# Transformer trunk with differential attention, gated MLP and sixteen-expert routing

A Trainium2 kernel in raw Bass, and a series of changes to it. Each change is traced through the code, then its result is given.

The kernel streams weight chunks through three `raw` slots. The scalar engine rounds each chunk into `w_hi`, the vector engine writes the remainder into `w_lo`, and the tensor engine multiplies both parts. Attention runs over NU = 40 units (8 heads of 5 token tiles): scores go to banks 0 to 3, the scalar engine takes `Exp`, the vector engine combines the two softmaxes, and the result is transposed through banks 4 and 5 and weighed into banks 6 and 7. The sixteen experts each take 24 weight chunks, and their outputs are scattered through bank 7 and added to `yacc`. The engines run separate instruction streams, ordered only by counting semaphores such as `tr_done`, `tr_ev`, `pv_done`, `o_ev`, `used` and `sc2_ev`.

## The inputs

The reference program's inputs, by name, type and shape:

~~~text
x_prompt: float32 [1, 128, 1024]
x_sample: float32 [1, 512, 1024]
cache_k: float32 [1, 1, 256, 8, 2, 64]
cache_v: float32 [1, 1, 256, 8, 128]
c: float32 [1, 1024]
c_ctx: float32 [1024]
w_ada: float32 [1, 1024, 6144]
b_ada: float32 [1, 6144]
norm1_g: float32 [1, 1024]
norm2_g: float32 [1, 1024]
w_in: float32 [1, 1024, 7168]
q_norm_g: float32 [1, 64]
k_norm_g: float32 [1, 64]
lambda_q1: float32 [1, 64]
lambda_k1: float32 [1, 64]
lambda_q2: float32 [1, 64]
lambda_k2: float32 [1, 64]
subln_g: float32 [1, 128]
gmlp_ln_g: float32 [1, 1024]
gmlp_ln_b: float32 [1, 1024]
w_spatial: float32 [1, 8, 128, 128]
b_spatial: float32 [1, 8, 128]
w_out: float32 [1, 1024, 1024]
w_router: float32 [1, 1024, 16]
w_gate_e: float32 [1, 16, 1024, 2048]
w_up_e: float32 [1, 16, 1024, 2048]
w_down_e: float32 [1, 16, 2048, 1024]
~~~

## The kernel

This version passes the check below. Parts that the changes do not touch are left out, as marked.

~~~python
from contextlib import ExitStack
import numpy as np
import concourse.bass as bass
from concourse import mybir
F32 = mybir.dt.float32
F32R = mybir.dt.float32r
U32 = mybir.dt.uint32
ALU = mybir.AluOpType
ACT = mybir.ActivationFunctionType
AX = mybir.AxisListType
P = 128
D = 1024
KT = D // P
LAT = 512
CTX = 128
NL = LAT // P
NT = NL + CTX // P
TOK = LAT + CTX
PAST = 256
NPAST = PAST // P
H = 8
HD = 64
VD = 128
G = 8
E = 16
FE = 2048
CAP_L = 2 * LAT // E
CAP_C = 2 * CTX // E
CAP = CAP_L + CAP_C
GRID_W = 64
EPS = 1e-6
LAMBDA_INIT = 0.8 - 0.6
CW = 512
CK = 4
NRAW = 3
NSPLIT = 4
BLOCKS = ([("ada", a) for a in range(4)]
          + [("k", 0), ("k", 1), ("q", 0), ("q", 1), ("v", 0), ("ada", 4), ("v", 1), ("ada", 5),
             ("zv", 0), ("ada", 6), ("zv", 1), ("ada", 7), ("ga", 0), ("ada", 8), ("ga", 1), ("ada", 9),
             ("zu", 0), ("ada", 10), ("zu", 1), ("ada", 11), ("gb", 0), ("gb", 1), ("wo", 0), ("wo", 1)])
COLUMN = {"q": 0, "k": 2, "v": 4, "zu": 6, "zv": 8, "ga": 10, "gb": 12}
NB = len(BLOCKS)
FIRST_WO = NB - 2
PRE = 2 * NB
EC = 24
GATES = [4, 5, 10, 11]
VEC = {0: 0, 1: 0, 2: 1, 3: 1, 6: 2, 7: 2, 8: 3, 9: 3}
SPATIAL_AFTER = BLOCKS.index(("ada", 8))
def is_in(kind):
    return kind in COLUMN
def piece_plan():
    plan = [("xt", i, "dve") for i in range(2 * NT)]
    for b, (kind, j) in enumerate(BLOCKS[:FIRST_WO]):
        if is_in(kind):
            plan += [(b, t, "act") for t in range(NT)]
        if b == SPATIAL_AFTER:
            plan += [("sp", i, "dve") for i in range(2 * NT)]
    return plan
PIECES = piece_plan()
PIECE_AT = {(a, i): n for n, (a, i, _) in enumerate(PIECES)}
RING = 6
def emptied_before(n, who):
    return sum(1 for p in PIECES[:n] if p[2] == who)
STAGED = [(b, t) for b, (kind, _) in enumerate(BLOCKS) if kind in ("v", "ga", "zu", "gb") for t in range(NT)]
STAGE_AT = {s: n for n, s in enumerate(STAGED)}
NSTAGE = 3
def stores_of(n):
    b, t = STAGED[n]
    kind = BLOCKS[b][0]
    return (2 if kind == "v" and t == NL else 1) if kind in ("v", "ga") else 0
def stage_stored(n):
    return 16 * sum(stores_of(m) for m in range(n % NSTAGE, n + 1, NSTAGE))
def multiplied(n):
    return sum(1 for m in range(n + 1) if stores_of(m) == 0)
NU = H * NT
def unit_keys(u):
    return (0, NPAST + NL) if u % NT < NL else (NPAST + NL, 1)
def transposed_plan():
    def of_head(h):
        return [("qk", h, i, 4) for i in range(0, 12, 4)]
    def of_unit(u):
        n = unit_keys(u)[1]
        return [("a", u, i, min(4, n - i)) for i in range(0, n, 4)]
    plan = of_head(0)
    for u in range(NU):
        if u >= 1:
            plan += of_unit(u - 1)
        if u % NT == 2 and u // NT + 1 < H:
            plan += of_head(u // NT + 1)
    return plan + of_unit(NU - 1)
TRANSPOSED = transposed_plan()
def transposed_upto(what, which):
    return max(n for n, p in enumerate(TRANSPOSED) if p[:2] == (what, which)) + 1
HT_STEP = {5: 0, 9: 1, 13: 2, 17: 3}
N_P2 = 2 * NT + 2 * NT + 3 * NT + NT + 2 + 3 * KT
def constants():
# ... lines 97 to 99 left out
    col = np.tile(np.arange(GRID_W, dtype=np.float32), LAT // GRID_W)[:, None] * inv
# ... lines 101 to 109 left out
    tokens = np.tile(np.arange(TOK, dtype=np.float32)[None], (P, 1))
    hilo = np.zeros((P, 2), np.float32)
    hilo[:4] = np.tile(np.eye(2, dtype=np.float32), (2, 1))
# ... lines 113 to 117 left out
def trunk_program(nc, A, O_y, O_ys, O_k, O_v):
    def scratch(name, shape):
        return nc.dram_tensor(name, shape, F32, kind="Internal").ap()
# ... lines 121 to 138 left out
    def tiles(d):
        return d.rearrange("(t p) n -> p t n", p=P)
    def chunk_source(n):
        kind, j = BLOCKS[n // 2]
        w = {"ada": w_ada, "wo": w_out}.get(kind, w_in)
        c = (COLUMN.get(kind, 0) + j) * CW
        r = (n % 2) * CK * P
        return w[r:r + CK * P, c:c + CW].rearrange("(k p) n -> p k n", p=P)
    def expert_source(e, i):
        if i < 16:
            w, fb, half = (w_gate, w_up)[i // 2 % 2], i // 4, i % 2
            return w[e, :, half * CK:half * CK + CK, fb * CW:fb * CW + CW] if isinstance(e, int) else \
                w[bass.ds(e, 1), :, half * CK:half * CK + CK, fb * CW:fb * CW + CW].rearrange("e p k n -> p (e k) n")
        half, q = (i - 16) // 4, (i - 16) % 4
        return w_down[e, :, q * CK:q * CK + CK, half * CW:half * CW + CW] if isinstance(e, int) else \
            w_down[bass.ds(e, 1), :, q * CK:q * CK + CK, half * CW:half * CW + CW].rearrange("e p k n -> p (e k) n")
# ... lines 155 to 157 left out
    def place(name, shape, dt=F32, offset=None):
        size = 4 * int(np.prod(shape[1:]))
        o = at[0] if offset is None else offset
        assert o + size <= end, (name, o + size - end)
        if offset is None:
            at[0] += (size + 31) // 32 * 32
        return nc.alloc_sbuf_tensor_at(name, list(shape), dt, offset=o)
# ... lines 165 to 167 left out
    MID = at[0]
    h_hi = place("h_hi", [P, KT, TOK], F32R)
    h_lo = place("h_lo", [P, KT, TOK], F32R)
    LOW = at[0]
# ... lines 172 to 188 left out
    KEEP = at[0]
# ... lines 190 to 202 left out
    WORK = at[0]
# ... lines 204 to 218 left out
    qT = place("qT", [P, 2, TOK])
    kT = place("kT", [P, 2, PAST + TOK])
    assert at[0] <= LOW
    NK = PAST + LAT
    at[0] = WORK
    o_t = place("o_t", [P, NT, D])
    p_0 = place("p_0", [P, 2, NK])
    p_1 = place("p_1", [P, 2, NK])
    aT = place("aT", [P, 2, NK])
    nbias = place("nbias", [P, 2, 2])
    rsum = place("rsum", [P, 2, 2])
    rinv = place("rinv", [P, 2])
    m_hi = place("m_hi", [P, KT, TOK], F32R, offset=MID)
    m_lo = place("m_lo", [P, KT, TOK], F32R, offset=MID + 4 * KT * TOK)
    at[0] = WORK + 4 * NT * D
    x2 = place("x2", [P, NT, D])
    gate1 = place("gate1", [P, 2, D])
    at[0] = KEEP
# ... lines 237 to 254 left out
    XE = at[0]
# ... lines 256 to 275 left out
    bank_all = nc.alloc_psum_tensor("banks", [P, 8, CW], F32)
    def bank(i):
        return bank_all[:, i, :]
    with ctx:
        def sem(name):
            return ctx.enter_context(nc.semaphore(name))
# ... lines 282 to 314 left out
        def raw_count(n):
            return 16 * (n // NRAW + 1)
        def wait_read(eng, n):
            b = n // 2
            kind, j = BLOCKS[b]
            if kind == "ada":
                eng.wait_ge(ada_done, j + 1)
            elif kind == "wo":
                eng.wait_ge(p2_done, 2 * NT + NT * (j + 1))
            else:
                eng.wait_ge(piece_done, PIECE_AT[b, NT - 1] + 1)
        @block.sync
        def _(sp):
            def load(n):
                if n >= NRAW:
                    sp.wait_ge(lo_done, n - NRAW + 1)
                src = chunk_source(n) if n < PRE else expert_source(0, n - PRE)
                sp.dma_start(raw[:, n % NRAW], src).then_inc(raw_in[n % NRAW], 16)
# ... lines 333 to 355 left out
            def gate_store(g):
                a = GATES[g]
                sp.wait_ge(conv_ev, a + 1)
                sp.dma_start(gate_d[:, g // 2, (g % 2) * CW:(g % 2 + 1) * CW], grow[:, g % 2, :]).then_inc(grow_out[g % 2], 16)
# ... lines 360 to 406 left out
            def load_head(h):
                p = h % 2
                if h == 0:
                    sp.wait_ge(piece_done, len(PIECES))
                if h >= 2:
                    sp.wait_ge(pv_done, NT * (h - 1))
                c = slice(h * P, h * P + P)
                sp.dma_start(q_h[:, p], tiles(q_d)[:, :, c]).then_inc(qkv_in[p], 16)
                sp.dma_start(k_h[:, p, 0:NPAST], ck[:, :, h, :]).then_inc(qkv_in[p], 16)
                sp.dma_start(k_h[:, p, NPAST:], tiles(k_d)[:, :, c]).then_inc(qkv_in[p], 16)
                sp.dma_start(v_h[:, p, 0:NPAST], cv[:, :, h, :]).then_inc(qkv_in[p], 16)
                sp.dma_start(v_h[:, p, NPAST:], tiles(v_d)[:, :, c]).then_inc(qkv_in[p], 16)
            for h in range(H):
                load_head(h)
            sp.wait_ge(o_ev, NU)
            sp.dma_start(x2[:, 0:NL, :], x_l).then_inc(x2_in, 16)
            sp.dma_start(x2[:, NL:NT, :], x_c).then_inc(x2_in, 16)
# ... lines 424 to 436 left out
            sp.dma_start(idx_b[:, :, :].rearrange("p e c -> p (e c)"),
                         idx_d.rearrange("e c -> (e c)").unsqueeze(0).broadcast_to([P, E * CAP])).then_inc(idxb_in, 16)
            sp.dma_start(tokens[:, :], A["tokens"]).then_inc(tok_in, 16)
            def expert_loads(e, last):
                for i in range(EC):
                    j = i + NRAW
                    if j >= EC and last:
                        continue
                    slot = (PRE + j) % NRAW
                    src = expert_source(e, j) if j < EC else expert_source(e + 1, j - EC)
                    if not last:
                        sp.lower_val(src.offset * 4)
                    sp.wait_ge(lo_done, e * EC + (PRE + i + 1))
                    sp.dma_start(raw[:, slot], src).then_inc(raw_in[slot], 16)
            with sp.Fori(0, E - 1) as e:
                expert_loads(e, False)
            expert_loads(E - 1, True)
            sp.wait_ge(sc2_done, 2 * NT * E)
            sp.wait_ge(x2_out, 16 * NT)
# ... lines 456 to 464 left out
        def _(act):
            def hi(n):
                act.wait_ge(raw_in[n % NRAW], raw_count(n))
                if n >= NSPLIT:
                    wait_read(act, n - NSPLIT)
                nc.scalar.activation(w_hi[:, n % NSPLIT], raw[:, n % NRAW], ACT.Copy).then_inc(hi_done, 1)
            def ahead(b):
                hi(2 * b + 2)
                hi(2 * b + 3)
            def take_root(n, width):
                act.wait_ge(var_ready, n + 1)
                nc.scalar.activation(root[:, 0:width], var[:, 0:width], ACT.Sqrt).then_inc(root_done, 1)
# ... lines 477 to 481 left out
            for t in range(NT):
                if t >= 1:
                    act.wait_ge(ssum_ready, t)
                nc.scalar.activation(x_junk[:, :], x_in[:, t, :], ACT.Square, accum_out=newton[:, t:t + 1]).then_inc(ssum_ready, 1)
            take_root(0, NT)
            act.wait_ge(lam_e, 1)
            nc.scalar.activation(lam[:, 2:4], lam[:, 0:2], ACT.Exp).then_inc(lam_x, 1)
            roots = [1]
            qk_pending = []
# ... lines 491 to 548 left out
            seen = [0]
            def copy_out(want):
                while seen[0] < want:
                    n = seen[0]
                    what, which, first, k = TRANSPOSED[n]
                    act.wait_ge(tr_done, n + 1)
                    ps = bank(4 + n % 2)
                    if what == "a":
                        if which >= 2 and first == 0:
                            act.wait_ge(pv_done, which - 1)
                        out = aT[:, which % 2, first * P:(first + k) * P]
                        nc.scalar.activation(out, ps[:, 0:k * P], ACT.Copy).then_inc(tr_ev, 1)
                    elif first < 4:
                        nc.scalar.activation(qT[:, which % 2, 0:4 * P], ps[:, 0:4 * P], ACT.Copy).then_inc(tr_ev, 1)
                    elif first < 8:
                        nc.scalar.activation(qT[:, which % 2, 4 * P:5 * P], ps[:, 0:P], ACT.Copy)
                        nc.scalar.activation(kT[:, which % 2, 0:3 * P], ps[:, P:4 * P], ACT.Copy).then_inc(tr_ev, 1)
                    else:
                        nc.scalar.activation(kT[:, which % 2, 3 * P:7 * P], ps[:, 0:4 * P], ACT.Copy).then_inc(tr_ev, 1)
                    seen[0] += 1
            copy_out(transposed_upto("qk", 0))
            for u in range(NU):
                nk = unit_keys(u)[1] * P
                for s in range(2):
                    act.wait_ge(nb_done[s], u + 1)
                    if u >= 2 and s == 0:
                        act.wait_ge(tr_done, transposed_upto("a", u - 2))
                    if u == 0 and s == 0:
                        act.wait_ge(ob_out, 32)
                    out = (p_0, p_1)[s][:, u % 2, 0:nk]
                    nc.scalar.activation(out, bank_all[:, 2 * s:2 * s + 2, :].rearrange("p a n -> p (a n)")[:, 0:nk], ACT.Exp,
                                         bias=nbias[:, u % 2, s:s + 1], scale=HD ** -0.5,
                                         accum_out=rsum[:, u % 2, s:s + 1]).then_inc(exp_done[s], 1)
                if u >= 1:
                    copy_out(transposed_upto("a", u - 1))
                if u % NT == 2 and u // NT + 1 < H:
                    copy_out(transposed_upto("qk", u // NT + 1))
            copy_out(len(TRANSPOSED))
            for t in range(NT):
                act.wait_ge(o_ev, NU)
                if t >= 1:
                    act.wait_ge(merged, t)
# ... lines 591 to 593 left out
            for p in range(2 * NT):
                t, half = p // 2, p % 2
                act.wait_ge(p2_done, p + 1)
                nc.scalar.activation(m_hi[:, 4 * half:4 * half + 4, t * P:(t + 1) * P],
                                     bank(p % RING).rearrange("p (k t) -> p k t", k=4), ACT.Copy).then_inc(mhi_ready, 1)
            hi(2 * FIRST_WO + 4)
            hi(2 * FIRST_WO + 5)
            for t in range(NT):
                act.wait_ge(x2_ready, t + 1)
                nc.scalar.activation(p_sq[:, :], x2[:, t, :], ACT.Square, accum_out=newton[:, 8 + t:9 + t]).then_inc(x2_sq, 1)
                take_root(roots[0], 1)
                roots[0] += 1
            hi(2 * FIRST_WO + 6)
            for t in range(NT):
                act.wait_ge(xn2_ready, t + 1)
                nc.scalar.activation(xn_hi[:, t, :], xn[t % 2][:, :], ACT.Copy).then_inc(xnhi_ready, 1)
            for t in range(NT):
                act.wait_ge(lgb_ready, t + 1)
                nc.scalar.activation(lg[:, t, :], lg[:, t, :], ACT.Exp, bias=rst[:, t, 0:1], scale=1.0,
                                     accum_out=rst[:, t, 1:2]).then_inc(lge_ready, 1)
            act.wait_ge(p2_ev, N_P2)
            def expert(e, first, last):
                for i in range(EC):
                    j = i + NRAW
                    if not (last and j >= EC):
                        act.wait_ge(raw_in[(PRE + j) % NRAW], e * (16 * EC // NRAW) + 16 * ((PRE + j) // NRAW + 1))
                        if first and j < NSPLIT:
                            wait_read(act, PRE + j - NSPLIT)
                        else:
                            act.wait_ge(used, e * EC + (j - NSPLIT + 1))
                        nc.scalar.activation(w_hi[:, j % NSPLIT], raw[:, (PRE + j) % NRAW], ACT.Copy).then_inc(hi_done, 1)
                    if i < 16 and i % 4 == 2:
                        fb = i // 4
                        act.wait_ge(used, e * EC + (i))
                        if not first or fb >= 2:
                            act.wait_ge(hid_ready, e * 4 + (fb - 1))
                        nc.scalar.activation(sg[:, fb % 2, :], bank(fb % 2 * 2)[0:CAP, :], ACT.Silu).then_inc(sg_ready, 1)
                    fb = HT_STEP.get(i)
                    if fb is not None:
                        act.wait_ge(ht_done, e * 4 + (fb + 1))
                        nc.scalar.activation(hT_hi[:, 4 * fb:4 * fb + 4, :], bank(6)[:, 0:4 * CAP].rearrange("p (k c) -> p k c", k=4),
                                             ACT.Copy).then_inc(hth_ready, 1)
                    if i in (20, 23):
                        half = int(i == 23)
                        act.wait_ge(used, e * EC + (20 + 4 * half))
                        nc.scalar.activation(ye_hi[:, half * CW:(half + 1) * CW], bank(4 + half)[0:CAP, :],
                                             ACT.Copy).then_inc(yeh_ready, 1)
            expert(0, True, False)
            with act.Fori(1, E - 1) as e:
                expert(e, False, False)
            expert(E - 1, False, True)
        @block.vector
        def _(dve):
            chain = [0]
            def link(ins):
                chain[0] += 1
                ins.then_inc(dv, 1)
                dve.wait_ge(dv, chain[0])
            def lo(n):
                dve.wait_ge(hi_done, n + 1)
                nc.vector.tensor_tensor(w_lo[:, n % NSPLIT], raw[:, n % NRAW], w_hi[:, n % NSPLIT], ALU.subtract).then_inc(lo_done, 1)
            def ahead(b):
                lo(2 * b + 2)
                lo(2 * b + 3)
            rooted = [0]
            def ask_root(ins):
                ins.then_inc(var_ready, 1)
            def finish_root(width, signal=None):
                rooted[0] += 1
                dve.wait_ge(root_done, rooted[0])
# ... lines 664 to 678 left out
            link(nc.vector.tensor_copy(cond[:, :, 0:2], sc))
            nc.vector.tensor_tensor(cond[:, :, 2:4], sc, cond[:, :, 0:2], ALU.subtract).then_inc(cond_ready, 1)
            lo(0)
            lo(1)
# ... lines 683 to 708 left out
            def conv(a):
                dve.wait_ge(conv_done, a + 1)
                if a in GATES:
                    g = GATES.index(a)
                    if g >= 2:
                        dve.wait_ge(grow_out[g % 2], 16)
                    nc.vector.tensor_copy(grow[:, g % 2, :], bank(7)[0:2, :]).then_inc(conv_ev, 1)
                else:
                    nc.vector.tensor_copy(mcol[:, VEC[a], 4 * (a % 2):4 * (a % 2) + 4, :].rearrange("p k c -> p (k c)"),
                                          bank(7)[:, 0:8]).then_inc(conv_ev, 1)
                dve.wait_ge(conv_ev, a + 1)
            def amplitude(out, vec, first):
                g = cols[:, first:first + KT].unsqueeze(2).broadcast_to([P, KT, 2])
                link(nc.vector.scalar_tensor_tensor(out=out[:, :, :], in0=mcol[:, vec, :, :], scalar=1.0, in1=g,
                                                    op0=ALU.add, op1=ALU.mult))
            def modulated(out, ps, k, n, amp, shift):
                v = ps.rearrange("p (k t) -> p k t", k=n)
                o = out.rearrange("p (k t) -> p k t", k=n)
                link(nc.vector.tensor_tensor(o, v, amp.unsqueeze(2).broadcast_to([P, n, P]), ALU.mult))
                return nc.vector.tensor_tensor(o, o, shift.unsqueeze(2).broadcast_to([P, n, P]), ALU.add)
            pending = []
            i_qk = [0]
            def qk_first():
                n = pending[0]
                dve.wait_ge(ev_act, emptied_before(PIECE_AT[n, NT - 1] + 1, "act"))
                nc.vector.tensor_reduce(var[:, 0:8 * NT], qk_sq[:, :, :].rearrange("p t (s d) -> p (t s) d", d=HD), axis=AX.X,
                                        op=ALU.add).then_inc(sq_free, 1)
                dve.wait_ge(sq_free, i_qk[0] + 1)
                nc.vector.tensor_scalar(var[:, 0:8 * NT], var[:, 0:8 * NT], 1.0 / HD, EPS, ALU.mult, ALU.add).then_inc(var_ready, 1)
# ... lines 738 to 753 left out
            for b in range(FIRST_WO):
# ... lines 755 to 780 left out
                if kind == "ga" and j == 0:
                    for t in range(NT):
                        last = nc.vector.bn_aggr(mv[:, t, :], bstat[:, t, :, :].rearrange("p a s -> p (a s)"))
                    link(last)
                    nc.vector.tensor_scalar(var[:, 0:NT], mv[:, :, 1], EPS, None, ALU.add).then_inc(var_ready, 1)
                    dve.wait_ge(var_ready, rooted[0] + 1)
                    finish_root(NT)
# ... lines 788 to 813 left out
                        bias = cols[:, 32 + 4 * half:36 + 4 * half].unsqueeze(2).broadcast_to([P, 4, P])
                        nc.vector.tensor_tensor(w, bank(n % RING).rearrange("p (g c) -> p g c", c=P), bias, ALU.add).then_inc(ev_dve, 1)
                    dve.wait_ge(ev_dve, emptied_before(PIECE_AT["sp", 2 * NT - 1] + 1, "dve"))
            ahead(FIRST_WO)
            amplitude(amp2, 3, 24)
            def combine(u):
                p, nk = u % 2, unit_keys(u)[1] * P
                dve.wait_ge(exp_done[0], u + 1)
                dve.wait_ge(exp_done[1], u + 1)
                link(nc.vector.reciprocal(rinv[:, :], rsum[:, p, :]))
                link(nc.vector.tensor_tensor(rinv[:, 1:2], rinv[:, 1:2], lam[:, 5:6], ALU.mult))
                link(nc.vector.tensor_scalar(p_1[:, p, 0:nk], p_1[:, p, 0:nk], rinv[:, 1:2], None, ALU.mult))
                nc.vector.scalar_tensor_tensor(out=p_0[:, p, 0:nk], in0=p_0[:, p, 0:nk], scalar=rinv[:, 0:1], in1=p_1[:, p, 0:nk],
                                               op0=ALU.mult, op1=ALU.subtract).then_inc(a_done, 1)
            def o_out(u):
                h, t = u // NT, u % NT
                dve.wait_ge(pv_done, u + 1)
                if u == 0:
                    dve.wait_ge(ob_out, 32)
                nc.vector.tensor_copy(o_t[:, t, h * P:(h + 1) * P], bank(6 + u % 2)[:, 0:P]).then_inc(o_ev, 1)
            for u in range(NU):
                nk = unit_keys(u)[1] * P
                for s in range(2):
# ... lines 837 to 839 left out
                    nb = nbias[:, u % 2, s:s + 1]
                    src = bank_all[:, 2 * s:2 * s + 2, :].rearrange("p a n -> p (a n)")[:, 0:nk]
                    link(nc.vector.tensor_reduce(nb, src, axis=AX.X, op=ALU.max))
                    nc.vector.tensor_scalar(nb, nb, -HD ** -0.5, None, ALU.mult).then_inc(nb_done[s], 1)
                if u >= 1:
                    combine(u - 1)
                if u >= 2:
                    o_out(u - 2)
            combine(NU - 1)
            o_out(NU - 2)
            o_out(NU - 1)
            dve.wait_ge(o_ev, NU)
            for t in range(NT):
                dve.wait_ge(osq_ready, t + 1)
                nc.vector.tensor_reduce(var[:, 8 * t:8 * t + 8], p_sq[:, :].rearrange("p (h d) -> p h d", d=VD), axis=AX.X, op=ALU.add).then_inc(merged, 1)
            dve.wait_ge(merged, NT)
            nc.vector.tensor_scalar(var[:, 0:8 * NT], var[:, 0:8 * NT], 1.0 / VD, EPS, ALU.mult, ALU.add).then_inc(var_ready, 1)
# ... lines 857 to 866 left out
            for p in range(2 * NT):
# ... lines 868 to 870 left out
                ml = m_lo[:, 4 * half:4 * half + 4, t * P:(t + 1) * P]
                nc.vector.tensor_tensor(ml, bank(p % RING).rearrange("p (k t) -> p k t", k=4), mh, ALU.subtract).then_inc(p2_ev, 1)
                n2[0] += 1
            dve.wait_ge(x2_in, 64)
            for half in range(2):
# ... lines 876 to 878 left out
                for t in range(NT):
# ... lines 880 to 882 left out
                    tmp = xw[:, (n % 2) * CW:(n % 2 + 1) * CW]
                    nc.vector.tensor_tensor(tmp, bank(n % RING), gate1[:, int(t == NL), c], ALU.mult).then_inc(p2_ev, 1)
                    n2[0] += 1
                    dve.wait_ge(p2_ev, n2[0])
                    last = nc.vector.tensor_tensor(x2[:, t, c], x2[:, t, c], tmp, ALU.add)
                    if half == 1:
# ... lines 889 to 920 left out
            for t in range(NT):
                dve.wait_ge(lge_ready, t + 1)
                link(nc.vector.reciprocal(rst[:, t, 3:4], rst[:, t, 1:2]))
                nc.vector.tensor_scalar(lg[:, t, :], lg[:, t, :], rst[:, t, 3:4], None, ALU.mult).then_inc(aff_ready, 1)
            for t in range(NT):
                n = n2[0]
                dve.wait_ge(p2_done, n + 1)
                nc.vector.tensor_copy(affT[:, t * P:(t + 1) * P], bank(n % RING)[0:E, 0:P]).then_inc(p2_ev, 1)
                n2[0] += 1
            dve.wait_ge(p2_ev, n2[0])
            for start, width, cap, off in ((0, LAT, CAP_L, 0), (LAT, CTX, CAP_C, CAP_L)):
                bufs = [affT, affW]
# ... lines 933 to 939 left out
            link(nc.vector.tensor_copy(idx_f[:, :], idx_u[:, :]))
            nc.vector.tensor_scalar(idx_f[:, CAP_L:CAP], idx_f[:, CAP_L:CAP], float(LAT), None, ALU.add).then_inc(idx_ready, 1)
            for dst in (idx_c, gate_c):
                n = n2[0]
                dve.wait_ge(p2_done, n + 1)
                nc.vector.tensor_copy(dst[:, :], bank(n % RING)[0:CAP, 0:E]).then_inc(p2_ev, 1)
                n2[0] += 1
            dve.wait_ge(p2_ev, n2[0])
            dve.wait_ge(idxb_in, 16)
            dve.wait_ge(x2_out, 16 * NT)
            for t in range(NL):
                nc.vector.tensor_scalar(sel_l[:, t, :, :], idx_b[:, :, 0:CAP_L], token[:, t:t + 1], None, ALU.is_equal)
            nc.vector.tensor_scalar(sel_c[:, :, :], idx_b[:, :, CAP_L:CAP], token[:, NL:NT], None, ALU.is_equal).then_inc(sel_ready, 1)
            xe4 = xeT[:, :, :].rearrange("p e (k c) -> p e k c", k=KT)
            for k in range(KT):
                for part in range(3):
# ... lines 956 to 959 left out
                    else:
                        out, src, cd = xe4[:, :, k, CAP_L:CAP], bank(n % RING)[:, 0:E * CAP_C].rearrange("p (e c) -> p e c", c=CAP_C), 1
                    nc.vector.tensor_scalar(out, src, amp2[:, k, cd:cd + 1], mcol[:, 2, k, cd:cd + 1], ALU.mult, ALU.add).then_inc(p2_ev, 1)
                    n2[0] += 1
            assert n2[0] == N_P2, n2[0]
            dve.wait_ge(p2_ev, N_P2)
            dve.wait_ge(tok_in, 16)
            nc.vector.memset(yacc[:, :, :], 0.0).then_inc(sc2_ev, 1)
            dve.wait_ge(sc2_ev, 1)
            link(nc.vector.tensor_scalar(xe_hi[:, :], xeT[:, 0, :], 1.0, None, ALU.mult))
            nc.vector.tensor_tensor(xe_lo[:, :], xeT[:, 0, :], xe_hi[:, :], ALU.subtract).then_inc(xe_ready, 1)
            def expert(e, first, last):
                def col(a, x):
                    return a[:, x:x + 1] if isinstance(x, int) else a[:, bass.ds(x, 1)]
                for i in range(EC):
                    j = i + NRAW
                    if not (last and j >= EC):
                        dve.wait_ge(hi_done, e * EC + (PRE + j + 1))
                        nc.vector.tensor_tensor(w_lo[:, j % NSPLIT], raw[:, (PRE + j) % NRAW], w_hi[:, j % NSPLIT],
                                                ALU.subtract).then_inc(lo_done, 1)
                    if i < 16 and i % 4 == 3:
                        fb = i // 4
                        dve.wait_ge(sg_ready, e * 4 + (fb + 1))
                        dve.wait_ge(used, e * EC + (i + 1))
                        if not first or fb >= 2:
                            dve.wait_ge(ht_done, e * 4 + (fb - 1))
                        nc.vector.scalar_tensor_tensor(out=hid[:, fb % 2, :], in0=bank(fb % 2 * 2 + 1)[0:CAP, :], scalar=col(gate_c, e),
                                                       in1=sg[:, fb % 2, :], op0=ALU.mult, op1=ALU.mult).then_inc(hid_ready, 1)
                    fb = HT_STEP.get(i)
                    if fb is not None:
                        dve.wait_ge(hth_ready, e * 4 + (fb + 1))
                        nc.vector.tensor_tensor(hT_lo[:, 4 * fb:4 * fb + 4, :], bank(6)[:, 0:4 * CAP].rearrange("p (k c) -> p k c", k=4),
                                                hT_hi[:, 4 * fb:4 * fb + 4, :], ALU.subtract).then_inc(ht_ready, 1)
                    if i == 16 and not last:
                        src = xeT[:, e + 1, :] if isinstance(e, int) else xeT[:, bass.ds(e + 1, 1), :].rearrange("p e n -> p (e n)")
                        dve.wait_ge(used, e * EC + 16)
                        nc.vector.tensor_scalar(xe_hi[:, :], src, 1.0, None, ALU.mult).then_inc(xeh_done, 1)
                        dve.wait_ge(xeh_done, e + 1)
                        nc.vector.tensor_tensor(xe_lo[:, :], src, xe_hi[:, :], ALU.subtract).then_inc(xe_ready, 1)
                    if i in (20, 23):
                        half = int(i == 23)
                        c = slice(half * CW, (half + 1) * CW)
                        dve.wait_ge(yeh_ready, e * 2 + (half + 1))
                        if half == 0:
                            nc.vector.tensor_scalar(selT[:, :], tokens[0:CAP, :], col(idx_c, e), None, ALU.is_equal)
                        nc.vector.tensor_tensor(ye_lo[:, c], bank(4 + half)[0:CAP, :], ye_hi[:, c], ALU.subtract).then_inc(ye_ready, 1)
                    if 2 <= i < 12 and not first:
                        added(e - 1, i - 2)
            def added(e, s):
                dve.wait_ge(sc2_done, e * (2 * NT) + (s + 1))
                w = yacc[:, s // 2, (s % 2) * CW:(s % 2 + 1) * CW]
                nc.vector.tensor_tensor(w, w, bank(7)[:, :], ALU.add).then_inc(sc2_ev, 1)
            expert(0, True, False)
            with dve.Fori(1, E - 1) as e:
                expert(e, False, False)
            expert(E - 1, False, True)
            for s in range(2 * NT):
                added(E - 1, s)
            dve.wait_ge(sc2_ev, 2 * NT * E + 1)
            dve.wait_ge(end_in, 48)
            for t in range(NT):
                link(nc.vector.tensor_tensor(yacc[:, t, :], yacc[:, t, :], gate2[:, int(t == NL), :], ALU.mult))
                nc.vector.tensor_tensor(x2_end[:, t, :], x2_end[:, t, :], yacc[:, t, :], ALU.add).then_inc(y_ready, 1)
        @block.gpsimd
        def _(pool):
            for p in range(2 * NT):
# ... lines 1026 to 1029 left out
                else:
                    k0 = 4 * (p - KT)
                    h, l = h_hi[:, k0:k0 + 4, LAT:TOK], h_lo[:, k0:k0 + 4, LAT:TOK]
                    src = src.rearrange("p (k t) -> p k t", k=4)
                nc.gpsimd.tensor_tensor(l, src, h, ALU.subtract).then_inc(h_ready, 1)
            pool.wait_ge(tab_ready, 1)
            for i in range(4):
# ... lines 1037 to 1050 left out
        def _(pe):
            def split3(ps, hi, lo, wh, wl, first, last):
                nc.tensor.matmul(ps, hi, wh, start=first, stop=False)
                nc.tensor.matmul(ps, lo, wh, start=False, stop=False)
                return nc.tensor.matmul(ps, hi, wl, start=False, stop=last)
            def piece(n):
                if n >= RING:
                    who = PIECES[n - RING][2]
                    pe.wait_ge(ev_act if who == "act" else ev_dve, emptied_before(n - RING + 1, who))
                return bank(n % RING)
            def ada(a, b):
                pe.wait_ge(lo_done, 2 * b + 2)
                if a >= 1:
                    pe.wait_ge(m4_ready, a)
                ps = bank(6)[0:4, :]
                for n in (2 * b, 2 * b + 1):
                    for k in range(CK):
                        kk = (n % 2) * CK + k
                        nc.tensor.matmul(ps, cond[:, kk, :], w_hi[:, n % NSPLIT, k, :], start=(kk == 0), stop=False)
                        last = nc.tensor.matmul(ps, cond[:, kk, :], w_lo[:, n % NSPLIT, k, :], start=False, stop=(kk == KT - 1))
                last.then_inc(ada_done, 1)
# ... lines 1072 to 1084 left out
            def token_pieces(lo_, hi_):
                for p in range(lo_, hi_):
                    ps = piece(p)
                    for i in range(4):
                        t, k = (i, p) if p < KT else (NL, 4 * (p - KT) + i)
                        last = nc.tensor.transpose(ps[:, i * P:(i + 1) * P], x_in[:, t, k * P:(k + 1) * P], ident[:, :])
                    last.then_inc(piece_done, 1)
# ... lines 1092 to 1116 left out
            for b in range(4, FIRST_WO):
# ... lines 1118 to 1120 left out
                else:
                    pe.wait_ge(lo_done, 2 * b + 2)
                    for t in range(NT):
                        ps = piece(PIECE_AT[b, t])
# ... lines 1125 to 1145 left out
            def transposes(want):
                while done[0] < want:
                    n = done[0]
                    what, which, first, k = TRANSPOSED[n]
                    if n >= 2:
                        pe.wait_ge(tr_ev, n - 1)
                    if what == "a":
                        pe.wait_ge(a_done, which + 1)
                    elif first == 0:
                        pe.wait_ge(qkv_in[which % 2], 80 * (which // 2 + 1))
                    for i in range(k):
                        m = first + i
                        if what == "a":
                            src = p_0[:, which % 2, m * P:(m + 1) * P]
                        else:
                            src = q_h[:, which % 2, m, :] if m < NT else k_h[:, which % 2, m - NT, :]
                        last = nc.tensor.transpose(bank(4 + n % 2)[:, i * P:(i + 1) * P], src, ident[:, :])
                    last.then_inc(tr_done, 1)
                    done[0] += 1
            def scores(u):
                h, t = u // NT, u % NT
                k0, nk = unit_keys(u)
                if t == 0:
                    pe.wait_ge(tr_ev, transposed_upto("qk", h))
                for s in range(2):
                    if u >= 1:
                        pe.wait_ge(exp_done[s], u)
                    q = qT[HD * s:HD * s + HD, h % 2, t * P:(t + 1) * P]
                    for b, w in ((0, min(nk, 4) * P), (1, (nk - 4) * P)):
                        if w > 0:
                            c = k0 * P + b * CW
                            last = nc.tensor.matmul(bank(2 * s + b)[:, 0:w], q, kT[HD * s:HD * s + HD, h % 2, c:c + w], start=True, stop=True)
                    last.then_inc(sc_done[s], 1)
            def weigh(u):
                h = u // NT
                k0, nk = unit_keys(u)
                pe.wait_ge(tr_ev, transposed_upto("a", u))
                if u >= 2:
                    pe.wait_ge(o_ev, u - 1)
                for k in range(nk):
                    last = nc.tensor.matmul(bank(6 + u % 2)[:, 0:P], aT[:, u % 2, k * P:(k + 1) * P], v_h[:, h % 2, k0 + k, :],
                                            start=(k == 0), stop=(k == nk - 1))
                last.then_inc(pv_done, 1)
            transposes(transposed_upto("qk", 0))
            for u in range(NU):
                scores(u)
                if u >= 1:
                    transposes(transposed_upto("a", u - 1))
                if u >= 2:
                    weigh(u - 2)
                if u % NT == 2 and u // NT + 1 < H:
                    transposes(transposed_upto("qk", u // NT + 1))
            transposes(len(TRANSPOSED))
            weigh(NU - 2)
            weigh(NU - 1)
            n2 = [0]
            def piece2():
                n = n2[0]
                if n >= RING:
                    pe.wait_ge(p2_ev, n - RING + 1)
                n2[0] += 1
                return bank(n % RING)
            pe.wait_ge(o_ev, NU)
            pe.wait_ge(tr_ev, len(TRANSPOSED))
            for p in range(2 * NT):
# ... lines 1211 to 1217 left out
            for half in range(2):
                b = FIRST_WO + half
                pe.wait_ge(lo_done, 2 * b + 2)
                for t in range(NT):
                    pe.wait_ge(p2_ev, 2 * t + 2)
                    ps = piece2()
                    for n in (2 * b, 2 * b + 1):
# ... lines 1225 to 1229 left out
            for t in range(NT):
                pe.wait_ge(xn2_ready, t + 1)
                for half in range(2):
# ... lines 1233 to 1236 left out
                    last.then_inc(p2_done, 1)
                pe.wait_ge(p2_ev, n2[0])
                ps = piece2()
                for k in range(KT):
# ... lines 1241 to 1249 left out
            for k in range(KT):
                c = slice(k * P, (k + 1) * P)
                for part in range(3):
# ... lines 1253 to 1262 left out
                    last.then_inc(p2_done, 1)
            pe.wait_ge(p2_ev, N_P2)
            def hid_transposes(e, fb):
                pe.wait_ge(hid_ready, e * 4 + (fb + 1))
                if not (isinstance(e, int) and e == 0 and fb == 0):
                    pe.wait_ge(ht_ready, e * 4 + fb)
                for k in range(4):
                    last = nc.tensor.transpose(bank(6)[:, k * CAP:(k + 1) * CAP], hid[:, fb % 2, k * P:(k + 1) * P], ident[0:CAP, 0:CAP])
                last.then_inc(ht_done, 1)
            def scatter(e, s):
                t, half = s // 2, s % 2
                pe.wait_ge(sc2_ev, e * (2 * NT) + (s + 1))
                if s == 0:
                    pe.wait_ge(ye_ready, e * 2 + 2)
                c = slice(half * CW, (half + 1) * CW)
                nc.tensor.matmul(bank(7), selT[:, t * P:(t + 1) * P], ye_hi[:, c], start=True, stop=False)
                nc.tensor.matmul(bank(7), selT[:, t * P:(t + 1) * P], ye_lo[:, c], start=False, stop=True).then_inc(sc2_done, 1)
            def expert(e, first, last_e):
                pe.wait_ge(xe_ready, e + 1)
                for i in range(EC):
                    s = i % NSPLIT
                    pe.wait_ge(lo_done, e * EC + (PRE + i + 1))
                    if i < 16:
                        fb, which, half = i // 4, i // 2 % 2, i % 2
                        ps = bank(fb % 2 * 2 + which)[0:CAP, :]
                        if half == 0 and (not first or fb >= 2):
                            pe.wait_ge(hid_ready, e * 4 + (fb - 1))
                        for k in range(CK):
                            kk = half * CK + k
                            c = slice(kk * CAP, (kk + 1) * CAP)
                            last = split3(ps, xe_hi[:, c], xe_lo[:, c], w_hi[:, s, k, :], w_lo[:, s, k, :], kk == 0, kk == KT - 1)
                    else:
                        half, q = (i - 16) // 4, (i - 16) % 4
                        ps = bank(4 + half)[0:CAP, :]
                        if q == 0 and not first:
                            pe.wait_ge(ye_ready, e * 2 + (half - 1))
                        pe.wait_ge(ht_ready, e * 4 + (q + 1))
                        for k in range(CK):
                            f = q * CK + k
                            last = split3(ps, hT_hi[:, f, :], hT_lo[:, f, :], w_hi[:, s, k, :], w_lo[:, s, k, :], f == 0, f == FE // P - 1)
                    last.then_inc(used, 1)
                    if HT_STEP.get(i) is not None:
                        hid_transposes(e, HT_STEP[i])
                    if 2 <= i < 12 and not first:
                        scatter(e - 1, i - 2)
# ... lines 1308 to 1313 left out
_INS = ["x_prompt", "x_sample", "cache_k", "cache_v", "c", "c_ctx", "w_ada", "b_ada", "norm1_g", "norm2_g", "w_in",
        "q_norm_g", "k_norm_g", "lambda_q1", "lambda_k1", "lambda_q2", "lambda_k2", "subln_g", "gmlp_ln_g",
        "gmlp_ln_b", "w_spatial", "b_spatial", "w_out", "w_router", "w_gate_e", "w_up_e", "w_down_e"]
_OUTS = [(1, CTX, D), (1, LAT, D), (1, 1, CTX, H, 2, HD), (1, 1, CTX, H, VD)]
def kernel(**inputs):
# ... lines 1319 to 1325 left out
    aps = {name[3:]: nc.dram_tensor(name, a.shape, _mybir.dt.from_np(a.dtype), kind="ExternalInput").ap()
           for name, a in arrays.items()}
    outs = [nc.dram_tensor(f"out_{i}", shape, F32, kind="ExternalOutput").ap() for i, shape in enumerate(_OUTS)]
# ... lines 1329 to 1332 left out
~~~

## The check

Each version is built for the chip and then run in the instruction-level simulator with its race detector on. The run must end, and the outputs must be finite and agree with the reference within bounds. A version can fail by a data race (a PSUM bank conflict among them), a semaphore race, a deadlock, NaN or inf, wrong values, a read of memory that it has not written, or a refusal by the build. The simulator fills memory that was never written with NaN and refuses most reads of bytes that still belong to an earlier tile.

## Change 1, to the kernel above

~~~diff
--- before.py
+++ after.py
@@ -442,11 +442,10 @@
                     j = i + NRAW
                     if j >= EC and last:
                         continue
+                    sp.wait_ge(lo_done, e * EC + (PRE + i + 1))
+                    sp.wait_ge(tok_in, 16)
                     slot = (PRE + j) % NRAW
                     src = expert_source(e, j) if j < EC else expert_source(e + 1, j - EC)
-                    if not last:
-                        sp.lower_val(src.offset * 4)
-                    sp.wait_ge(lo_done, e * EC + (PRE + i + 1))
                     sp.dma_start(raw[:, slot], src).then_inc(raw_in[slot], 16)
             with sp.Fori(0, E - 1) as e:
                 expert_loads(e, False)
@@ -612,6 +611,7 @@
                 nc.scalar.activation(lg[:, t, :], lg[:, t, :], ACT.Exp, bias=rst[:, t, 0:1], scale=1.0,
                                      accum_out=rst[:, t, 1:2]).then_inc(lge_ready, 1)
             act.wait_ge(p2_ev, N_P2)
+            nc.scalar.activation(xe_hi[:, :], xeT[:, 0, :], ACT.Copy).then_inc(xeh_done, 1)
             def expert(e, first, last):
                 for i in range(EC):
                     j = i + NRAW
@@ -633,11 +633,18 @@
                         act.wait_ge(ht_done, e * 4 + (fb + 1))
                         nc.scalar.activation(hT_hi[:, 4 * fb:4 * fb + 4, :], bank(6)[:, 0:4 * CAP].rearrange("p (k c) -> p k c", k=4),
                                              ACT.Copy).then_inc(hth_ready, 1)
+                    if i == 16 and not last:
+                        act.wait_ge(used, e * EC + 16)
+                        act.wait_ge(p2_ev, N_P2)
+                        nc.scalar.activation(xe_hi[:, :], xeT[:, e + 1, :] if isinstance(e, int) else
+                                             xeT[:, bass.ds(e + 1, 1), :].rearrange("p e n -> p (e n)"), ACT.Copy).then_inc(xeh_done, 1)
                     if i in (20, 23):
                         half = int(i == 23)
                         act.wait_ge(used, e * EC + (20 + 4 * half))
-                        nc.scalar.activation(ye_hi[:, half * CW:(half + 1) * CW], bank(4 + half)[0:CAP, :],
-                                             ACT.Copy).then_inc(yeh_ready, 1)
+                        act.wait_ge(p2_ev, N_P2)
+                        g = gate_c[:, e:e + 1] if isinstance(e, int) else gate_c[:, bass.ds(e, 1)]
+                        nc.scalar.activation(ye_hi[:, half * CW:(half + 1) * CW], bank(4 + half)[0:CAP, :], ACT.Copy,
+                                             scale=g).then_inc(yeh_ready, 1)
             expert(0, True, False)
             with act.Fori(1, E - 1) as e:
                 expert(e, False, False)
@@ -964,9 +971,8 @@
             assert n2[0] == N_P2, n2[0]
             dve.wait_ge(p2_ev, N_P2)
             dve.wait_ge(tok_in, 16)
-            nc.vector.memset(yacc[:, :, :], 0.0).then_inc(sc2_ev, 1)
-            dve.wait_ge(sc2_ev, 1)
-            link(nc.vector.tensor_scalar(xe_hi[:, :], xeT[:, 0, :], 1.0, None, ALU.mult))
+            link(nc.vector.memset(yacc[:, :, :], 0.0))
+            dve.wait_ge(xeh_done, 1)
             nc.vector.tensor_tensor(xe_lo[:, :], xeT[:, 0, :], xe_hi[:, :], ALU.subtract).then_inc(xe_ready, 1)
             def expert(e, first, last):
                 def col(a, x):
@@ -983,18 +989,15 @@
                         dve.wait_ge(used, e * EC + (i + 1))
                         if not first or fb >= 2:
                             dve.wait_ge(ht_done, e * 4 + (fb - 1))
-                        nc.vector.scalar_tensor_tensor(out=hid[:, fb % 2, :], in0=bank(fb % 2 * 2 + 1)[0:CAP, :], scalar=col(gate_c, e),
-                                                       in1=sg[:, fb % 2, :], op0=ALU.mult, op1=ALU.mult).then_inc(hid_ready, 1)
+                        nc.vector.tensor_tensor(hid[:, fb % 2, :], bank(fb % 2 * 2 + 1)[0:CAP, :], sg[:, fb % 2, :], ALU.mult).then_inc(hid_ready, 1)
                     fb = HT_STEP.get(i)
                     if fb is not None:
                         dve.wait_ge(hth_ready, e * 4 + (fb + 1))
                         nc.vector.tensor_tensor(hT_lo[:, 4 * fb:4 * fb + 4, :], bank(6)[:, 0:4 * CAP].rearrange("p (k c) -> p k c", k=4),
                                                 hT_hi[:, 4 * fb:4 * fb + 4, :], ALU.subtract).then_inc(ht_ready, 1)
                     if i == 16 and not last:
+                        dve.wait_ge(xeh_done, e + 2)
                         src = xeT[:, e + 1, :] if isinstance(e, int) else xeT[:, bass.ds(e + 1, 1), :].rearrange("p e n -> p (e n)")
-                        dve.wait_ge(used, e * EC + 16)
-                        nc.vector.tensor_scalar(xe_hi[:, :], src, 1.0, None, ALU.mult).then_inc(xeh_done, 1)
-                        dve.wait_ge(xeh_done, e + 1)
                         nc.vector.tensor_tensor(xe_lo[:, :], src, xe_hi[:, :], ALU.subtract).then_inc(xe_ready, 1)
                     if i in (20, 23):
                         half = int(i == 23)
@@ -1002,7 +1005,8 @@
                         dve.wait_ge(yeh_ready, e * 2 + (half + 1))
                         if half == 0:
                             nc.vector.tensor_scalar(selT[:, :], tokens[0:CAP, :], col(idx_c, e), None, ALU.is_equal)
-                        nc.vector.tensor_tensor(ye_lo[:, c], bank(4 + half)[0:CAP, :], ye_hi[:, c], ALU.subtract).then_inc(ye_ready, 1)
+                        nc.vector.scalar_tensor_tensor(out=ye_lo[:, c], in0=bank(4 + half)[0:CAP, :], scalar=col(gate_c, e),
+                                                       in1=ye_hi[:, c], op0=ALU.mult, op1=ALU.subtract).then_inc(ye_ready, 1)
                     if 2 <= i < 12 and not first:
                         added(e - 1, i - 2)
             def added(e, s):
@@ -1015,7 +1019,7 @@
             expert(E - 1, False, True)
             for s in range(2 * NT):
                 added(E - 1, s)
-            dve.wait_ge(sc2_ev, 2 * NT * E + 1)
+            dve.wait_ge(sc2_ev, 2 * NT * E)
             dve.wait_ge(end_in, 48)
             for t in range(NT):
                 link(nc.vector.tensor_tensor(yacc[:, t, :], yacc[:, t, :], gate2[:, int(t == NL), :], ALU.mult))
@@ -1271,7 +1275,8 @@
                 last.then_inc(ht_done, 1)
             def scatter(e, s):
                 t, half = s // 2, s % 2
-                pe.wait_ge(sc2_ev, e * (2 * NT) + (s + 1))
+                if not (isinstance(e, int) and e == 0 and s == 0):
+                    pe.wait_ge(sc2_ev, e * (2 * NT) + s)
                 if s == 0:
                     pe.wait_ge(ye_ready, e * 2 + 2)
                 c = slice(half * CW, (half + 1) * CW)
~~~

This change moves the hi-part copies of `xeT` to the scalar engine, applies `gate_c` to `ye_hi` and `ye_lo` instead of `hid`, drops the memset's `sc2_ev` increment, and makes weight loads wait on `tok_in`. Two things are to be checked: whether `xeh_done`, `used` and `xe_ready` order every write and read of `xe_hi`, and whether `scatter`'s `sc2_ev` thresholds still protect `bank(7)` until `added` has read it.

`nc.scalar.activation(xe_hi[:, :], xeT[:, 0, :], ACT.Copy)` follows `act.wait_ge(p2_ev, N_P2)`, so `xeT` is complete, and it raises `xeh_done` to 1. The vector engine waits for 1, forms `xe_lo` and raises `xe_ready`. Before refilling `xe_hi`, the scalar engine waits for `used` at `e * EC + 16`. By then the sixteen gate and up chunks of expert e have read it, and they began behind `xe_ready` at e + 1, which followed the vector engine's read. The refill raises `xeh_done` to e + 2, the count awaited before `xe_lo` is rewritten. Every access to `xe_hi` is ordered.

`sc2_ev` now counts only `added`, ten per expert. `scatter(e, s)` is preceded by 10e + s results and waits for 10e + s additions, so `bank(7)` has been read. The final wait is 160 = 10 × 16, and `link` finishes the memset first.

`hid` carries no weight now, while `ye_hi` and `ye_lo` sum to `gate_c` times the bank. The weight is per slot, hence per partition, and commutes with the down projection.

Verdict: it passes the check.

Result: the version passed the check.

## Change 2, to the kernel above

~~~diff
--- before.py
+++ after.py
@@ -33,6 +33,7 @@
 CW = 512
 CK = 4
 NRAW = 3
+NP = 3
 NSPLIT = 4
 BLOCKS = ([("ada", a) for a in range(4)]
           + [("k", 0), ("k", 1), ("q", 0), ("q", 1), ("v", 0), ("ada", 4), ("v", 1), ("ada", 5),
@@ -83,11 +84,11 @@
         return [("a", u, i, min(4, n - i)) for i in range(0, n, 4)]
     plan = of_head(0)
     for u in range(NU):
-        if u >= 1:
-            plan += of_unit(u - 1)
+        if u >= 2:
+            plan += of_unit(u - 2)
         if u % NT == 2 and u // NT + 1 < H:
             plan += of_head(u // NT + 1)
-    return plan + of_unit(NU - 1)
+    return plan + of_unit(NU - 2) + of_unit(NU - 1)
 TRANSPOSED = transposed_plan()
 def transposed_upto(what, which):
     return max(n for n, p in enumerate(TRANSPOSED) if p[:2] == (what, which)) + 1
@@ -222,12 +223,12 @@
     NK = PAST + LAT
     at[0] = WORK
     o_t = place("o_t", [P, NT, D])
-    p_0 = place("p_0", [P, 2, NK])
-    p_1 = place("p_1", [P, 2, NK])
+    p_0 = place("p_0", [P, NP, NK])
+    p_1 = place("p_1", [P, NP, NK])
     aT = place("aT", [P, 2, NK])
     nbias = place("nbias", [P, 2, 2])
-    rsum = place("rsum", [P, 2, 2])
-    rinv = place("rinv", [P, 2])
+    rsum = place("rsum", [P, NP, 2])
+    rinv = place("rinv", [P, 2, 2])
     m_hi = place("m_hi", [P, KT, TOK], F32R, offset=MID)
     m_lo = place("m_lo", [P, KT, TOK], F32R, offset=MID + 4 * KT * TOK)
     at[0] = WORK + 4 * NT * D
@@ -571,16 +572,16 @@
                 nk = unit_keys(u)[1] * P
                 for s in range(2):
                     act.wait_ge(nb_done[s], u + 1)
-                    if u >= 2 and s == 0:
-                        act.wait_ge(tr_done, transposed_upto("a", u - 2))
+                    if u >= NP and s == 0:
+                        act.wait_ge(tr_done, transposed_upto("a", u - NP))
                     if u == 0 and s == 0:
                         act.wait_ge(ob_out, 32)
-                    out = (p_0, p_1)[s][:, u % 2, 0:nk]
+                    out = (p_0, p_1)[s][:, u % NP, 0:nk]
                     nc.scalar.activation(out, bank_all[:, 2 * s:2 * s + 2, :].rearrange("p a n -> p (a n)")[:, 0:nk], ACT.Exp,
                                          bias=nbias[:, u % 2, s:s + 1], scale=HD ** -0.5,
-                                         accum_out=rsum[:, u % 2, s:s + 1]).then_inc(exp_done[s], 1)
-                if u >= 1:
-                    copy_out(transposed_upto("a", u - 1))
+                                         accum_out=rsum[:, u % NP, s:s + 1]).then_inc(exp_done[s], 1)
+                if u >= 2:
+                    copy_out(transposed_upto("a", u - 2))
                 if u % NT == 2 and u // NT + 1 < H:
                     copy_out(transposed_upto("qk", u // NT + 1))
             copy_out(len(TRANSPOSED))
@@ -817,13 +818,13 @@
             ahead(FIRST_WO)
             amplitude(amp2, 3, 24)
             def combine(u):
-                p, nk = u % 2, unit_keys(u)[1] * P
+                p, nk = u % NP, unit_keys(u)[1] * P
                 dve.wait_ge(exp_done[0], u + 1)
                 dve.wait_ge(exp_done[1], u + 1)
-                link(nc.vector.reciprocal(rinv[:, :], rsum[:, p, :]))
-                link(nc.vector.tensor_tensor(rinv[:, 1:2], rinv[:, 1:2], lam[:, 5:6], ALU.mult))
-                link(nc.vector.tensor_scalar(p_1[:, p, 0:nk], p_1[:, p, 0:nk], rinv[:, 1:2], None, ALU.mult))
-                nc.vector.scalar_tensor_tensor(out=p_0[:, p, 0:nk], in0=p_0[:, p, 0:nk], scalar=rinv[:, 0:1], in1=p_1[:, p, 0:nk],
+                link(nc.vector.reciprocal(rinv[:, u % 2, :], rsum[:, p, :]))
+                link(nc.vector.tensor_tensor(rinv[:, u % 2, 1:2], rinv[:, u % 2, 1:2], lam[:, 5:6], ALU.mult))
+                link(nc.vector.tensor_scalar(p_1[:, p, 0:nk], p_1[:, p, 0:nk], rinv[:, u % 2, 1:2], None, ALU.mult))
+                nc.vector.scalar_tensor_tensor(out=p_0[:, p, 0:nk], in0=p_0[:, p, 0:nk], scalar=rinv[:, u % 2, 0:1], in1=p_1[:, p, 0:nk],
                                                op0=ALU.mult, op1=ALU.subtract).then_inc(a_done, 1)
             def o_out(u):
                 h, t = u // NT, u % NT
@@ -843,11 +844,11 @@
                     nc.vector.tensor_scalar(nb, nb, -HD ** -0.5, None, ALU.mult).then_inc(nb_done[s], 1)
                 if u >= 1:
                     combine(u - 1)
-                if u >= 2:
-                    o_out(u - 2)
+                if u >= 4:
+                    o_out(u - 4)
             combine(NU - 1)
-            o_out(NU - 2)
-            o_out(NU - 1)
+            for u in range(NU - 4, NU):
+                o_out(u)
             dve.wait_ge(o_ev, NU)
             for t in range(NT):
                 dve.wait_ge(osq_ready, t + 1)
@@ -1156,7 +1157,7 @@
                     for i in range(k):
                         m = first + i
                         if what == "a":
-                            src = p_0[:, which % 2, m * P:(m + 1) * P]
+                            src = p_0[:, which % NP, m * P:(m + 1) * P]
                         else:
                             src = q_h[:, which % 2, m, :] if m < NT else k_h[:, which % 2, m - NT, :]
                         last = nc.tensor.transpose(bank(4 + n % 2)[:, i * P:(i + 1) * P], src, ident[:, :])
~~~

This change gives `p_0`, `p_1` and `rsum` three slots and `rinv` two, and delays probability transposes in `TRANSPOSED`, their copies in `copy_out`, and the `o_out` calls. Two things are to be checked: whether `transposes`, reaching the next head before `weigh(u - 2)`, can always obtain its `tr_ev` and `qkv_in` counts, and whether each `Exp` write waits until slot `u % NP` is free.

`TRANSPOSED` now holds head 0 (entries 0 to 2), unit 0 (3, 4), head 1 (5 to 7) and unit 1 (8, 9). At u = 2 the tensor engine asks up to unit 1 and crosses head 1. Entry n needs n − 1 copies: entry 6 needs unit 0 copied, entry 9 needs head 1 copied. The scalar engine makes both in its own step 2, after an `Exp` whose scores were issued before these transposes. At u = 7 the crossing meets head 2, which needs `qkv_in[0]` at 160. `load_head(2)` waits for `pv_done` at 5, and `weigh(4)` was issued at u = 6. For head h + 1, with h at least 1, it is `weigh(5h - 1)`, one step before the crossing at 5h + 2. Both counts arrive.

`Exp` of unit u writes the slot last held by unit u − 3 and waits for `tr_done` through that unit, transposed at step u − 2. Those transposes waited for `a_done`, the last instruction of `combine(u - 3)`, which also ends the reads of `p_1` and `rsum`. The slot is free.

`weigh(u - 2)` asks for `o_ev` at u − 3, exactly what `o_out(u - 4)` supplies in step u.

Verdict: it passes the check.

Result: the version passed the check.

## Change 3, on top of change 2

~~~diff
--- before.py
+++ after.py
@@ -84,11 +84,11 @@
         return [("a", u, i, min(4, n - i)) for i in range(0, n, 4)]
     plan = of_head(0)
     for u in range(NU):
-        if u >= 2:
-            plan += of_unit(u - 2)
+        if u >= 1:
+            plan += of_unit(u - 1)
         if u % NT == 2 and u // NT + 1 < H:
             plan += of_head(u // NT + 1)
-    return plan + of_unit(NU - 2) + of_unit(NU - 1)
+    return plan + of_unit(NU - 1)
 TRANSPOSED = transposed_plan()
 def transposed_upto(what, which):
     return max(n for n, p in enumerate(TRANSPOSED) if p[:2] == (what, which)) + 1
@@ -582,7 +582,7 @@
                                          accum_out=rsum[:, u % NP, s:s + 1]).then_inc(exp_done[s], 1)
                 if u >= 2:
                     copy_out(transposed_upto("a", u - 2))
-                if u % NT == 2 and u // NT + 1 < H:
+                if u % NT == 3 and u // NT + 1 < H:
                     copy_out(transposed_upto("qk", u // NT + 1))
             copy_out(len(TRANSPOSED))
             for t in range(NT):
@@ -1190,12 +1190,13 @@
             transposes(transposed_upto("qk", 0))
             for u in range(NU):
                 scores(u)
-                if u >= 1:
-                    transposes(transposed_upto("a", u - 1))
+                if u >= 3:
+                    weigh(u - 3)
                 if u >= 2:
-                    weigh(u - 2)
-                if u % NT == 2 and u // NT + 1 < H:
+                    transposes(transposed_upto("a", u - 2))
+                if u % NT == 3 and u // NT + 1 < H:
                     transposes(transposed_upto("qk", u // NT + 1))
+            weigh(NU - 3)
             transposes(len(TRANSPOSED))
             weigh(NU - 2)
             weigh(NU - 1)
~~~

This change restores the earlier `transposed_plan`, moves the next head's transposes and copies to `u % NT == 3`, and has the tensor engine run `weigh(u - 3)` before transposing unit `u - 2`. Two things are to be checked: whether `transposes` and `copy_out` reach the entries of `TRANSPOSED` in steps that never wait on each other in a circle, and whether `weigh`'s `o_ev` wait is always met by `o_out(u - 4)`.

`TRANSPOSED` places head h + 1 directly behind unit 5h + 1. At step u the tensor engine asks for unit u − 2, and at u = 5h + 3 for head h + 1. `copy_out` asks for the same entries in the same step, so neither engine needs an entry that the other takes up later. At u = 3 these are unit 1 (entries 5, 6) and head 1 (7 to 9). Entry 9 needs eight copies, the last three made in scalar step 3 behind an `Exp` whose scores were issued first, the others earlier. Head 2 at u = 8 needs `pv_done` at 5, from `weigh(4)` at u = 7. Copying unit u − 2 needs `weigh(u - 4)`, from step u − 1. `Exp` of unit u needs unit u − 3 transposed, also step u − 1. No circle forms.

`weigh(u - 3)` asks for `o_ev` at u − 4, that is `o_out(u - 5)`, which runs in vector step u − 1 on the result of `weigh(u - 5)`, issued at tensor step u − 2. After the loop `weigh(37)` needs `o_out(35)`, done in step 39; `weigh(38)` and `weigh(39)` need `o_out(36)` and `o_out(37)`, whose products precede them. Each wait is met.

Verdict: it passes the check.

Result: the version passed the check.

## Change 4, on top of change 1

~~~diff
--- before.py
+++ after.py
@@ -443,7 +443,6 @@
                     if j >= EC and last:
                         continue
                     sp.wait_ge(lo_done, e * EC + (PRE + i + 1))
-                    sp.wait_ge(tok_in, 16)
                     slot = (PRE + j) % NRAW
                     src = expert_source(e, j) if j < EC else expert_source(e + 1, j - EC)
                     sp.dma_start(raw[:, slot], src).then_inc(raw_in[slot], 16)
~~~

This change removes the `tok_in` wait that preceded each weight load in `expert_loads`. Two things are to be checked: whether `lo_done` alone orders each load into `raw[:, slot]` after all reads of that slot, and whether every reader of `tokens` is still ordered after its load by the `tok_in` wait in the vector engine's stream.

`expert_loads` fills slot `(PRE + j) % NRAW` with chunk PRE + 24e + i + 3, where PRE is 56 and j is i + 3. With three slots, the chunk it replaces is PRE + 24e + i. The remaining wait asks for `lo_done` at `e * EC + (PRE + i + 1)`, the count raised when the vector engine has finished `w_lo` for that very chunk. That subtraction reads `raw` after waiting for `hi_done` on the same chunk, so the scalar engine's read is finished as well. Both readers of the slot are done before the load is issued. EC = 24 is a multiple of 3, so the slot number is the same for every expert, and `raw_in` grows by 128 per slot and expert, as the scalar wait expects.

`tokens` is read by the vector instruction that writes `selT` from `tokens[0:CAP, :]`. `dve.wait_ge(tok_in, 16)` stands in that engine's own stream before expert 0, and 16 is the full increment of the single load. The weight loads write only `raw` and never touch `tokens`, so their order against that load protects nothing.

Verdict: it passes the check.

Result: the version passed the check.

## Change 5, on top of change 1

~~~diff
--- before.py
+++ after.py
@@ -989,7 +989,8 @@
                         dve.wait_ge(used, e * EC + (i + 1))
                         if not first or fb >= 2:
                             dve.wait_ge(ht_done, e * 4 + (fb - 1))
-                        nc.vector.tensor_tensor(hid[:, fb % 2, :], bank(fb % 2 * 2 + 1)[0:CAP, :], sg[:, fb % 2, :], ALU.mult).then_inc(hid_ready, 1)
+                        nc.vector.scalar_tensor_tensor(out=hid[:, fb % 2, :], in0=bank(fb % 2 * 2 + 1)[0:CAP, :], scalar=col(gate_c, e),
+                                                       in1=sg[:, fb % 2, :], op0=ALU.mult, op1=ALU.mult).then_inc(hid_ready, 1)
                     fb = HT_STEP.get(i)
                     if fb is not None:
                         dve.wait_ge(hth_ready, e * 4 + (fb + 1))
~~~

This change computes `hid` as the up projection times `gate_c` times `sg`, in place of the up projection times `sg`. Two things are to be checked: whether each expert's contribution to `yacc` carries `gate_c` exactly once along the path through `hid`, `ye_hi` and `ye_lo`, and whether the read of `col(gate_c, e)` is ordered after the write of `gate_c`.

In the version it starts from, `ye_hi` is `bank(4 + half)` copied with `scale=g`, where `g` is column e of `gate_c`, and `ye_lo` is the same bank times `col(gate_c, e)` minus `ye_hi`. Their sum is the weight times the down projection; `scatter` sends both through `selT` and `added` puts the result into `yacc`. That path already carries the weight once. The new instruction multiplies `hid` by the same column. `hid` is transposed into `hT_hi` and `hT_lo` and enters the down projection linearly, so the bank already holds the weighted output, and `yacc` receives the square of the weight. A weight of 0.5 counts as 0.25.

`gate_c` is written by the vector engine itself with an increment of `p2_ev`, and that engine waits for `N_P2` before expert 0. The read is ordered, so the column is right but applied twice.

At the end `yacc` times `gate2` is added to `x2_end` for all five token tiles, four latent and one context. The error is a missing share of every expert contribution rather than rounding, so both hidden-state outputs hold wrong values.

Verdict: it gives wrong values.

Result: the version gave wrong values.

~~~text
output 0 (1, 128, 1024): relative error 1.432e-01 (under 2e-2 is asked for); farthest at (0, 29, 656): -0.6423354148864746 for 15.083681106567383
output 1 (1, 512, 1024): relative error 1.379e-01 (under 2e-2 is asked for); farthest at (0, 87, 613): -13.208057403564453 for -29.505619049072266
output 2 (1, 1, 128, 8, 2, 64): relative error 5.765e-07 (under 2e-2 is asked for); farthest at (0, 0, 89, 6, 1, 46): 0.1489376574754715 for 0.14892622828483582
output 3 (1, 1, 128, 8, 128): relative error 6.082e-07 (under 2e-2 is asked for); farthest at (0, 0, 9, 7, 108): -6.487429141998291 for -6.487447738647461
~~~

## Change 6, to the kernel above

~~~diff
--- before.py
+++ after.py
@@ -964,8 +964,7 @@
             assert n2[0] == N_P2, n2[0]
             dve.wait_ge(p2_ev, N_P2)
             dve.wait_ge(tok_in, 16)
-            nc.vector.memset(yacc[:, :, :], 0.0).then_inc(sc2_ev, 1)
-            dve.wait_ge(sc2_ev, 1)
+            link(nc.vector.memset(yacc[:, :, :], 0.0))
             link(nc.vector.tensor_scalar(xe_hi[:, :], xeT[:, 0, :], 1.0, None, ALU.mult))
             nc.vector.tensor_tensor(xe_lo[:, :], xeT[:, 0, :], xe_hi[:, :], ALU.subtract).then_inc(xe_ready, 1)
             def expert(e, first, last):
@@ -1015,7 +1014,7 @@
             expert(E - 1, False, True)
             for s in range(2 * NT):
                 added(E - 1, s)
-            dve.wait_ge(sc2_ev, 2 * NT * E + 1)
+            dve.wait_ge(sc2_ev, 2 * NT * E)
             dve.wait_ge(end_in, 48)
             for t in range(NT):
                 link(nc.vector.tensor_tensor(yacc[:, t, :], yacc[:, t, :], gate2[:, int(t == NL), :], ALU.mult))
@@ -1271,7 +1270,8 @@
                 last.then_inc(ht_done, 1)
             def scatter(e, s):
                 t, half = s // 2, s % 2
-                pe.wait_ge(sc2_ev, e * (2 * NT) + (s + 1))
+                if not (isinstance(e, int) and e == 0 and s == 0):
+                    pe.wait_ge(sc2_ev, e * (2 * NT) + s)
                 if s == 0:
                     pe.wait_ge(ye_ready, e * 2 + 2)
                 c = slice(half * CW, (half + 1) * CW)
~~~

This change takes the `yacc` memset off `sc2_ev`, orders it with `link` instead, and lowers the waits on `sc2_ev` in `scatter` and before the final output by one. Two things are to be checked: whether each `scatter` into `bank(7)` still waits for the `added` that read the preceding result, and whether the memset of `yacc` completes before the first `added` uses it.

With the memset off `sc2_ev`, only `added` raises it, once for each of the 2 * NT = 10 pieces of an expert. `scatter(e, s)` writes `bank(7)` after 10e + s earlier results and now waits for `e * (2 * NT) + s`, the count at which all of them have been read. `added(e, s)` in turn waits for `sc2_done` at 10e + s + 1, so it reads only a finished result. In the loop, e = 1 calls `scatter(0, 0)` with a threshold of 0, which passes at once. No expert result is pending then, and the bank's attention use ended before `pe.wait_ge(o_ev, NU)`. The wait ahead of the output is 160 = 10 × 16, the exact number of additions.

`link` increments `dv` on the memset and makes the vector engine wait for that count before its next instruction. Each `added` comes later in the same engine's stream, so it finds the memset of `yacc` finished. The tensor engine never touches `yacc`; its matmuls in `scatter` write only `bank(7)`, and it needs no signal that the memset has ended.

Verdict: it passes the check.

Result: the version passed the check.

## Change 7, on top of change 2

~~~diff
--- before.py
+++ after.py
@@ -844,11 +844,11 @@
                     nc.vector.tensor_scalar(nb, nb, -HD ** -0.5, None, ALU.mult).then_inc(nb_done[s], 1)
                 if u >= 1:
                     combine(u - 1)
-                if u >= 4:
-                    o_out(u - 4)
+                if u >= 2:
+                    o_out(u - 2)
             combine(NU - 1)
-            for u in range(NU - 4, NU):
-                o_out(u)
+            o_out(NU - 2)
+            o_out(NU - 1)
             dve.wait_ge(o_ev, NU)
             for t in range(NT):
                 dve.wait_ge(osq_ready, t + 1)
@@ -1190,12 +1190,13 @@
             transposes(transposed_upto("qk", 0))
             for u in range(NU):
                 scores(u)
-                if u >= 1:
-                    transposes(transposed_upto("a", u - 1))
+                if u >= 3:
+                    weigh(u - 3)
                 if u >= 2:
-                    weigh(u - 2)
+                    transposes(transposed_upto("a", u - 2))
                 if u % NT == 2 and u // NT + 1 < H:
                     transposes(transposed_upto("qk", u // NT + 1))
+            weigh(NU - 3)
             transposes(len(TRANSPOSED))
             weigh(NU - 2)
             weigh(NU - 1)
~~~

This change calls `o_out` two units behind instead of four, and has the tensor engine run `weigh(u - 3)` before transposing unit `u - 2`. Two things are to be checked: whether `o_out(u - 2)` can get `pv_done` without blocking work that `weigh(u - 2)` needs, and whether the next head's transposes at `u % NT == 2` find `qkv_in` reachable, given the `pv_done` wait in `load_head`.

`o_out(u - 2)` is the last work of vector step u, behind `nb_done` for unit u and `combine(u - 1)`. Its `pv_done` count of u − 1 comes from `weigh(u - 2)`, which follows `scores(u + 1)` at tensor step u + 1. Those scores need `Exp` of unit u, already enabled. The weigh needs unit u − 2 copied in scalar step u from transposes fed by `combine(u - 2)`, a vector step earlier, and `o_ev` at u − 3 from `o_out(u - 4)`. None of this stands behind the waiting instruction. After the loop, `weigh(NU - 3)` releases `o_out(37)` before the last transposes need `combine(39)`.

`TRANSPOSED` puts head h + 1 directly behind unit 5h. At u = 5h + 2 both `transposes` and `copy_out` ask for unit 5h and then that head. `load_head(h + 1)` waits for `pv_done` at 5h, that is `weigh(5h - 1)`. At this u, `weigh(u - 3)` is that very unit and stands before the transposes. For head 2 it is `weigh(4)` at u = 7, giving 5, after which `qkv_in[0]` climbs to 160. Head 1 has no `pv_done` wait. The counts are reachable.

Verdict: it passes the check.

Result: the version passed the check.
